# A change to a kernel

A Trainium2 kernel in raw Bass. Each change is traced through the code before it is run; then its result is given, and at the end why.

## The inputs

From the reference program:

~~~python
D_MODEL = 1024
BATCH = 1
SEQ = 512
DEPTH = 2
HEAD_DIM = 64
N_HEADS_A = 8
N_HEADS_B = 8
WIDTH_A = N_HEADS_A * HEAD_DIM
WIDTH_B = N_HEADS_B * HEAD_DIM
DILATED_CONFIGS = ((128, 1), (512, 4), (2048, 16))
SEG = 128
Q_BLOCK = 128
RET_HEADS = 4
RET_QK_DIM = D_MODEL // RET_HEADS
RET_V_DIM = 2 * D_MODEL // RET_HEADS
RET_CHUNK = 128
MLP_HIDDEN = 4 * D_MODEL
RMS_EPS = 1e-6
GN_EPS = 1e-6
EVEN_IN = 3 * WIDTH_A + 3 * WIDTH_B + N_HEADS_B
ODD_IN = 6 * D_MODEL
N_EVEN = (DEPTH + 1) // 2
N_ODD = DEPTH // 2
kernel_name = "hybrid_dilated_fox_retention_trunk"
_drawn_inputs = setup_inputs
def setup_inputs(seed: int = 0) -> dict:
    key = jax.random.key(seed)
    ks = jax.random.split(key, 12)
    f32 = jnp.float32
    out_scale = (2.0 * DEPTH) ** -0.5
    def dense(k, shape, fan_in, scale=1.0):
        return jax.random.normal(k, shape, f32) * (scale * fan_in ** -0.5)
    return {
        "x": jax.random.normal(ks[0], (BATCH, SEQ, D_MODEL), f32),
        "norm_mix_g": 1.0 + 0.02 * jax.random.normal(ks[1], (DEPTH, D_MODEL), f32),
        "norm_ffn_g": 1.0 + 0.02 * jax.random.normal(ks[2], (DEPTH, D_MODEL), f32),
        "even_w_in": dense(ks[3], (N_EVEN, D_MODEL, EVEN_IN), D_MODEL),
        "even_b_f": 2.0 + 0.5 * jax.random.normal(ks[4], (N_EVEN, N_HEADS_B), f32),
        "even_w_out": dense(ks[5], (N_EVEN, WIDTH_A + WIDTH_B, D_MODEL), WIDTH_A + WIDTH_B, out_scale),
        "odd_w_in": dense(ks[6], (N_ODD, D_MODEL, ODD_IN), D_MODEL),
        "odd_w_out": dense(ks[7], (N_ODD, 2 * D_MODEL, D_MODEL), 2 * D_MODEL, out_scale),
        "ffn_w_in": dense(ks[8], (DEPTH, D_MODEL, MLP_HIDDEN), D_MODEL),
        "ffn_w_out": dense(ks[9], (DEPTH, MLP_HIDDEN, D_MODEL), MLP_HIDDEN, out_scale),
        "final_g": 1.0 + 0.02 * jax.random.normal(ks[10], (D_MODEL,), f32),
    }
def setup_inputs(seed=0):
    import zlib
    import numpy as np
    out = dict(_drawn_inputs(seed))
    spreads = {}
    factors = {'norm_mix_g': 3.677, 'norm_ffn_g': 3.289, 'final_g': 2.927}
    for name, (base, spread) in spreads.items():
        noise = np.random.default_rng([zlib.crc32(name.encode()), seed]).standard_normal(out[name].shape)
        drawn = base * np.exp(spread * noise) if base else spread * noise
        out[name] = jnp.asarray(drawn.astype(out[name].dtype))
    for name, factor in factors.items():
        out[name] = (out[name] * factor).astype(out[name].dtype)
    return out
~~~

## The kernel

This version passes the check below. Parts that the changes do not touch are left out, as marked.

~~~python
from contextlib import ExitStack
import numpy as np
import concourse.bass as bass
from concourse import mybir
F32 = mybir.dt.float32
F32R = mybir.dt.float32r
BF16 = mybir.dt.bfloat16
ALU = mybir.AluOpType
ACT = mybir.ActivationFunctionType
P = 128
S = 512
D = 1024
TT = S // P
KT = D // P
HD = 64
WA = 512
NHEAD = 16
NFOX = 8
RH = 4
# ... lines 20 to 23 left out
NEG = -1e30
# ... lines 25 to 34 left out
PRODUCTS = ((0, True, (-1, 6), (-1, 2), (1, 0), False),
# ... lines 36 to 49 left out
USES = [("mlp", s, v) for s in range(2 * CHUNKS) for v in VALUES[s % 2]] + ODD_USES
# ... lines 51 to 65 left out
def load_tile(key):
    kind, n, part = key
    if kind in ("mlp", "vg"):
# ... lines 69 to 80 left out
def use_tile(key):
    kind, n, part = key
    if kind in ("mlp", "vg"):
# ... lines 84 to 115 left out
def e_bank(j):
    return j if j < 4 else j % 2
def e_first_job(n):
    return 4 * n + (1 if n >= 1 else 0)
# ... lines 120 to 124 left out
def e_aev(job):
    return job + 1 if job < GATE_JOB else job
STEPS = {7: [(0, None, None, None)],
# ... lines 128 to 140 left out
         22: [(11, 10, 9, None)],
         23: [(12, 11, 10, 4)],
         24: [(13, 12, 11, None), (14, 13, 12, 5), (15, 14, 13, None)]}
# ... lines 144 to 162 stand in the diff
    out_tiles = out.rearrange("b (t p) d -> (b t) p d", p=P)
    w_even = even_w_in[0]
    w_eout = even_w_out[0]
    w_odd = odd_w_in[0]
    w_oout = odd_w_out[0]
    with ExitStack() as ctx:
        def sb(name, shape, dt=F32):
            return ctx.enter_context(nc.sbuf_tensor(name, shape, dt))
        def sem(name):
            return ctx.enter_context(nc.semaphore(name))
# ... lines 173 to 180 left out
        arena_r = sb("arena_r", [P, 16, S], F32R)
        gain = sb("gain", [P, D])
        arena_at = nc.sbuf_base
        arena = sb("arena", [P, 10752])
        x_q = nc.alloc_sbuf_tensor_at("x_q", [P, TT * D], F32R, offset=x_at)
        arena_q = nc.alloc_sbuf_tensor_at("arena_q", [P, 10752], F32R, offset=arena_at)
        arena_f = nc.alloc_sbuf_tensor_at("arena_f", [P, KT * NFOX], F32, offset=arena_r_at)
        w_slots.append(nc.alloc_sbuf_tensor_at("w_raw", [P, 2, 4, 512], F32R, offset=raw_at + 4 * 4096))
        h_ops = nc.alloc_sbuf_tensor_at("h_ops", [P, 8, 2, 4, 256], F32R, offset=h_at)
        h_f = nc.alloc_sbuf_tensor_at("h_f", [P, 16384], F32, offset=h_at)
        ident = sb("ident", [P, P])
        ident_bf = sb("ident_bf", [P, P], BF16)
# ... lines 193 to 200 stand in the diff
        half_neg = sb("half_neg", [P, 1])
        gn_stats = sb("gn_stats", [P, 4, 6])
        gn_mv = sb("gn_mv", [P, 4, 2])
        gn_var = sb("gn_var", [P, 4])
# ... lines 205 to 223 stand in the diff
        junk = arena[:, 6656:7680]
        xn_start = h_f[:, 4096:6144].rearrange("p (s n) -> p s n", s=2)
        junk_start = arena[:, 8192:9216]
# ... lines 227 to 255 left out
        def residual_part(i, t):
            rows, cols = PRODUCTS[i][4]
# ... lines 258 to 260 left out
        def used(use):
            kind, n, part = USES[use]
# ... lines 263 to 274 left out
        rq_parts = arena_q[:, 4096:8192].rearrange("p (a w k n) -> p a w k n", a=2, w=2, k=2)
        att_parts = arena_q[:, 8192:10752].rearrange("p (a n) -> p a n", a=2)
        att_tmp = gain[:, :].rearrange("p (s n) -> p s n", s=2)
        y_sb = arena[:, 0:2048].rearrange("p (t n) -> p t n", t=TT)
        decay = arena[:, 2048:4096].rearrange("p (h n) -> p h n", h=RH)
        rv_parts = [arena_q[:, o:o + 2048].rearrange("p (t n) -> p t n", t=TT) for o in (4096, 6144)]
        rv_f = arena[:, 6144:8192].rearrange("p (t n) -> p t n", t=TT)
# ... lines 282 to 287 stand in the diff
        bank = [ctx.enter_context(nc.psum_tensor(f"bank{i}", [P, 512], F32)) for i in range(8)]
        raw_landed = [sem(f"raw_landed{c}") for c in range(4)]
        hi_split = sem("hi_split")
        lo_split = sem("lo_split")
        job_done = sem("job_done")
        aev = sem("aev")
        lev = sem("lev")
        dev = sem("dev")
        x_landed = [sem(f"x_landed{t}") for t in range(TT)]
        ident_landed = sem("ident_landed")
        const_landed = sem("const_landed")
# ... lines 299 to 312 left out
        xn_ready = sem("xn_ready")
# ... lines 314 to 317 left out
        gate_abs = sem("gate_abs")
        gate_min = sem("gate_min")
        gate_exp = sem("gate_exp")
# ... lines 321 to 339 stand in the diff
        m_hi = sem("m_hi")
        m_lo = sem("m_lo")
        t_made = {v: [sem(f"t_made_{v}_{half}") for half in range(2)] for v in (T1, T2, T3, T4)}
# ... lines 343 to 382 left out
        def _(sp):
            def load_x(t):
                sp.dma_start(x[:, t, :], x_tiles[t]).then_inc(x_landed[t], 16)
            def quarter(n, c, srcs):
# ... lines 387 to 390 left out
                for e, src in enumerate(srcs):
                    dst = raw[:, c, e, :]
                    if len(src.shape) == 3:
                        dst = dst.rearrange("p (w n) -> p w n", w=2)
                    sp.dma_start(dst, src).then_inc(raw_landed[c], 16)
# ... lines 396 to 411 left out
            sp.dma_start(ident[:, :], c_ident).then_inc(ident_landed, 16)
# ... lines 413 to 415 left out
            load_x(1)
            for c in range(2, 4):
                quarter(0, c, first[2 * c:2 * c + 2])
# ... lines 419 to 426 stand in the diff
            for n in range(1, PAN_O):
                panel(n, e_panel(n))
            sp.wait_ge(pv_done, NHEAD)
            for t in range(TT):
# ... lines 431 to 436 left out
            def tile_free(key, half):
                kind, n, part = key
# ... lines 439 to 473 left out
            def block_in(key):
                kind, n, part = key
                tile = load_tile(key)
                k, c = {B11: (0, 0), B21: (1, 0), "B12": (0, 1), B22: (1, 1), 0: (0, 0), 1: (1, 1)}[part]
                for half in range(2):
                    tile_free(key, half)
                    dst = raws[tile][:, 1024 * half:1024 * half + 1024].rearrange("p (k n) -> p k n", k=2)
                    if kind == "qk":
                        r0 = 512 * k + 256 * half
                        for kk in range(2):
                            src = w_odd[r0 + P * kk:r0 + P * kk + P, 0:2 * D].rearrange("p (w n) -> p w n", w=2)
# ... lines 485 to 495 left out
                    src = w[r0 + 256 * half:r0 + 256 * half + 256, c0:c0 + 512].rearrange("(k p) n -> p k n", p=P)
# ... lines 497 to 515 left out
        def _(pe):
            def turn_xn(norm, t):
                pe.wait_ge(xn_ready, 4 * norm + t + 1)
                for b in range(2):
# ... lines 520 to 524 left out
                    dst = bank[4 + 2 * (t % 2) + b]
# ... lines 526 to 615 left out
            def scores_unit(h, u):
                q = 3 * h + u
                ready = ((4 * h - 1), 4 * h, 4 * h + 1)[u]
                if ready > 0:
                    pe.wait_ge(logit_ready, ready)
                if u == 0:
                    pe.wait_ge(lev, e_lev(e_job_of(h // 2, 1)))
                dst = bank[2 + q % 2]
                col = 0
                head, st = h % 2, (h // 2) % 2
# ... lines 626 to 630 left out
                for tb in UNITS[u]:
                    n = P * (tb + 1)
                    tokens = slice(P * tb, P * tb + P)
                    pe.matmul(dst[:, col:col + n], q_stack[:, st, head, tokens], k_stack[:, st, head, 0:n],
                              start=True, stop=False)
                    mm = pe.matmul(dst[:, col:col + n], q_stack[:, st, head, tokens], k_lo[:, st, head, 0:n],
                                   start=False, stop=not fox)
                    if fox:
                        mm = pe.matmul(dst[:, col + n - P:col + n], ident_bf[:, :], causal_bf[:, :],
# ... lines 640 to 682 stand in the diff
                for k in ks:
                    if t == 0 and k % 2 == 0:
                        pe.wait_ge(lo_split, 4 * n + k // 2 + 1)
                    if j == e_first_job(6):
                        pe.wait_ge(oT_lo, k + 1)
                    for i, (a, b) in enumerate(PASSES):
                        mm = pe.matmul(bank[out_bank(j)][:, :], oT[a][:, k, P * t:P * t + P], panel_part(w, b, k),
# ... lines 690 to 692 left out
            def e_job_free(j):
                if j < 2:
                    return
                p = {29: 25, 30: 26}.get(j, j - 2)
# ... lines 697 to 703 stand in the diff
                    pe.wait_ge(dev, 1 + p - 24)
            def value_part(q, c):
                pe.wait_ge(lo_split, c + 1)
                pe.wait_ge(hT_lo, 2 * q + 1 + c // 2)
                for k in (2 * c, 2 * c + 1):
                    for i, (a, b) in enumerate(PASSES):
                        mm = pe.matmul(bank[e_bank(q)][:, :], hT[a][:, k, P * q:P * q + P], panel_part(1, b, k),
# ... lines 711 to 743 left out
            def k_tile(j, k):
                n = (j - 1) // 4
                q, w = j - e_first_job(n), (n + 1) % 2
                if n >= 6:
                    if k == 0 and j < 27:
                        e_job_free(j)
                    if k == 0 and j == 27:
                        pe.wait_ge(logit_ready, 4 * NHEAD)
# ... lines 752 to 758 left out
                    c = 256 * (q % 2) + P * (q // 2)
                    project(j, k, lambda k, a: panel_part(w, a, k)[:, c:c + P], lambda k, b: hT[b][:, k, :])
# ... lines 761 to 769 stand in the diff
                elif what == 2 and g is not None:
                    turn_prob(g, u)
# ... lines 772 to 779 left out
            last = STEPS[24]
# ... lines 781 to 799 left out
            def qk_part(h, q, part, tokens, waits):
                use = USE["qk", h, part]
                first = QK_BANK[q]
                for k in range(4):
                    if waits:
                        w_ready(use, k)
                    for i, (a, b) in enumerate(PASSES):
                        stat = w_slots[use_slot(use)][:, a, k, P * q:P * q + P]
                        if tokens is None:
                            mov, dst = h_ops[:, part:part + 3:2, b, k, :], bank[first][:, :].rearrange("p (t n) -> p t n", t=2)
                        else:
                            mov, dst = h_ops[:, part + 2 * tokens, b, k, :], bank[first][:, 256 * tokens:256 * tokens + 256]
# ... lines 812 to 857 left out
            def value_gate(h, i, tiles=range(2)):
# ... lines 859 to 863 left out
                for b in tiles:
# ... lines 865 to 878 left out
                    for k in range(4):
                        if b == 0:
                            w_ready(use, k)
                        for n, (p, q) in enumerate(PASSES):
                            mm = pe.matmul(bank[first + b][:, :], h_ops[:, H_BLOCK[op], p, k, P * b:P * b + P],
                                           w_slots[use_slot(use)][:, q, k, :],
                                           start=(i < 3 and k == 0 and n == 0), stop=(k == 3 and n == 2),
                                           skip_group_check=True)
# ... lines 887 to 960 left out
        def _(act):
# ... lines 962 to 986 left out
            def half_sum():
# ... lines 988 to 990 left out
                nc.scalar.activation(junk_end[:, 512:D], x[:, token_tile(4, TT - 1), 512:D], ACT.Square,
                                     accum_out=ssum[:, 0:1]).then_inc(half_square, 1)
# ... lines 993 to 999 left out
            def h_parts(norm, t):
                for b in range(2):
                    act.wait_ge(xnT_done, 8 * norm + 2 * t + b + 1)
                    src = bank[4 + 2 * (t % 2) + b][:, :].rearrange("p (k n) -> p k n", k=4)
# ... lines 1004 to 1069 left out
            def mlp(g):
                stage, last = 2 * g, g % CHUNKS == CHUNKS - 1
# ... lines 1072 to 1167 left out
            nc.scalar.activation(wf_stack[:, :, 0:32].rearrange("p k (a n) -> p k a n", a=4),
                                 wf.rearrange("p k (a n) -> p k a n", a=1).to_broadcast([P, KT, 4, NFOX]),
                                 ACT.Copy).then_inc(wf_hi, 1)
            def exps(h, tbs):
                for tb in tbs:
                    c = ORDER.index(tb)
# ... lines 1174 to 1196 stand in the diff
                for q in range(4):
                    j = e_first_job(n) + q
                    if n < 7:
                        split(n + 1, q, n % 2, e_first_job(n) if q == 0 else None)
                    elif q < 2:
                        w_hi(0, 0, q)
                    if kind == "v":
                        act.wait_ge(job_done, j + 1)
                        if i == 0:
# ... lines 1206 to 1212 stand in the diff
                        if pair >= 2:
                            act.wait_ge(score_done, 6 * (pair - 1))
                        st, src = pair % 2, bank[j % 2]
                        for head, own in enumerate(ROWS):
                            if which == 0:
                                last = nc.scalar.activation(q_stack[own, st, head, :], src[own, :], ACT.Copy,
                                                            scale=HD ** -0.5)
                            else:
                                for rows in ROWS:
                                    last = nc.scalar.activation(k_stack[rows, st, head, :], src[own, :], ACT.Copy)
                        last.then_inc(aev, 1)
# ... lines 1224 to 1239 left out
            def r_qk_hi(h, q):
                act.wait_ge(qk_done, 4 * h + q + 1)
                src = bank[QK_BANK[q]]
                nc.scalar.activation(rq_parts[:, 0, q // 2, q % 2, :], src[:, :], ACT.Copy).then_inc(qk_hi, 1)
            def r_att_hi(h, s):
                o, n = ATT_OFF[s], S - P * s
                act.wait_ge(att_prod, 4 * h + s + 1)
                nc.scalar.activation(att_parts[:, 0, o:o + n], att_tmp[:, s % 2, 0:n], ACT.Copy).then_inc(att_hi, 1)
# ... lines 1248 to 1252 left out
            def r_turn(h, k):
                act.wait_ge(yT_done, 4 * h + k + 1)
                act.wait_ge(rs_done, 4 * (h + 1) + 4)
                nc.scalar.activation(yT[0][:, k, :], bank[4 + k][:, :], ACT.Copy).then_inc(yT_hi, 1)
            def last_turn(t):
                act.wait_ge(yT_done, 4 * (RH - 1) + t + 1)
                nc.scalar.activation(yT_last[0][:, :, P * t:P * t + P],
                                     bank[4 + t][:, :].rearrange("p (k n) -> p k n", k=4), ACT.Copy).then_inc(yT_hi, 1)
            def vg_copy(h, n, b):
# ... lines 1262 to 1264 left out
                dst, first = ((rv_f[:, b, :], 2), (y_sb[:, 2 + b, :], 0), (y_sb[:, b, :], 0))[n]
                nc.scalar.activation(dst, bank[first + b][:, :], ACT.Copy).then_inc(vg_copied[n], 1)
            def r_v_hi(h, t):
                if t < 2:
                    act.wait_ge(vg_summed, 6 * h + t + 1)
                    src = rv_f[:, t, :]
                else:
                    act.wait_ge(p_done, use_done(USE["vg", h, T4], t - 2))
                    src = bank[t][:, :]
# ... lines 1274 to 1350 left out
        def _(dve):
# ... lines 1352 to 1363 left out
            def normed(norm, t):
# ... lines 1365 to 1372 left out
                for f in range(halves):
                    c = slice(f * D // halves, (f + 1) * D // halves)
                    nc.vector.scalar_tensor_tensor(out=xn_of(norm)[:, t % 2, c], in0=x[:, token_tile(norm, t), c], scalar=rstd[:, t:t + 1],
                                                   in1=gain[:, c], op0=ALU.mult, op1=ALU.mult).then_inc(xn_ready, 1)
            def hT_parts(norm, t):
                for b in range(2):
# ... lines 1379 to 1381 left out
                    nc.vector.tensor_tensor(hT[1][:, 4 * b:4 * b + 4, c:c + P],
                                            bank[4 + 2 * (t % 2) + b][:, :].rearrange("p (k n) -> p k n", k=4),
                                            hi, ALU.subtract).then_inc(hT_lo, 1)
            def h_parts(norm, t):
                for b in range(2):
                    if norm == 2 or t < 2 or b == 1:
# ... lines 1388 to 1391 left out
                        nc.vector.tensor_tensor(h_ops[:, block, 1, :, c:c + P], f32_block(norm, t, b),
                                                h_ops[:, block, 0, :, c:c + P].bitcast(F32),
                                                ALU.subtract).then_inc(hT_lo, 1)
            def residual(parity, f, t, jobs_done):
                dve.wait_ge(job_done, jobs_done)
                v = x[:, t, 512 * f:512 * f + 512]
                nc.vector.tensor_tensor(v, bank[parity][:, :], v, ALU.add).then_inc(dev, 1)
            def use_lo(key, half):
                use = USE[key]
                dve.wait_ge(m_hi, 2 * use + half + 1)
                nc.vector.tensor_tensor(w_flat(use_slot(use), 1, half),
                                        raws[use_tile(key)][:, 1024 * half:1024 * half + 1024],
                                        w_flat(use_slot(use), 0, half).bitcast(F32), ALU.subtract).then_inc(m_lo, 1)
# ... lines 1405 to 1419 left out
            split(0, 3, 1)
            norm_of(2)
            norm_of(3)
# ... lines 1423 to 1429 stand in the diff
            nc.vector.tensor_tensor(wf_stack[:, :, 32:GATE_COLS], wf, wf_stack[:, :, 0:NFOX].bitcast(F32),
                                    ALU.subtract).then_inc(wf_lo, 1)
            def logits(h, u):
# ... lines 1433 to 1442 stand in the diff
                col = 0
                for tb in UNITS[u]:
                    n = P * (tb + 1)
                    c = ORDER.index(tb)
                    tab = table[:, h % 2, S - n:S] if h < 8 else table[:, h % 2, 0:n]
                    nc.vector.tensor_tensor_reduce(
                        out=prob[:, h % 2, OFF[tb]:OFF[tb] + n], in0=bank[2 + (3 * h + u) % 2][:, col:col + n],
# ... lines 1450 to 1485 stand in the diff
                for q in range(4):
# ... lines 1487 to 1492 stand in the diff
                        st, src = pair % 2, bank[j % 2]
                        for head, own in enumerate(ROWS):
                            if which == 0:
                                last = nc.vector.scalar_tensor_tensor(
                                    out=q_stack[ROWS[1 - head], st, head, :], in0=src[own, :], scalar=HD ** -0.5,
                                    in1=q_stack[own, st, head, :].bitcast(F32), op0=ALU.mult, op1=ALU.subtract)
                            else:
                                last = nc.vector.tensor_tensor(k_lo[own, st, head, :], src[own, :],
                                                               k_stack[own, st, head, :].bitcast(F32), ALU.subtract)
                        last.then_inc(lev, 1)
# ... lines 1503 to 1523 left out
                if n == 0:
                    dve.wait_ge(gate_low, 1)
                    nc.vector.scalar_tensor_tensor(out=gate[:, 0, :], in0=bank[GATE_JOB % 2][0:NFOX, :],
                                                   scalar=bias_f[:, 0:1], in1=gate[:, 2, :], op0=ALU.add,
                                                   op1=ALU.add).then_inc(dev, 1)
                    dve.wait_ge(dev, 1)
                    nc.vector.scalar_tensor_tensor(out=gate[:, 1, :], in0=gate[:, 0, :], scalar=-1.0, in1=gate[:, 0, :],
                                                   op0=ALU.mult, op1=ALU.max).then_inc(gate_abs, 1)
# ... lines 1532 to 1534 left out
                    nc.vector.tensor_tensor_scan(negc, gate[:, 1, :], gate[:, 3, :], 0.0, ALU.add,
                                                 ALU.subtract).then_inc(negc_ready, 1)
            h_parts(1, TT - 1)
            def operand_sum(stage, count, which):
                a = a_blocks(stage)
                if which == S1:
                    nc.vector.tensor_tensor(s_tmp, a["21"], a["22"], ALU.subtract).then_inc(s_made, 1)
                elif which == S2:
                    dve.wait_ge(s_made, count + 1)
                    nc.vector.tensor_tensor(s_tmp, s_tmp, a["11"], ALU.subtract).then_inc(s_made, 1)
                elif which == S4:
                    dve.wait_ge(s_made, count + 2)
                    nc.vector.tensor_tensor(a["12"], a["12"], s_tmp, ALU.add).then_inc(s_made, 1)
                else:
                    dve.wait_ge(s_made, count + 3)
                    nc.vector.tensor_tensor(a["21"], a["11"], a["21"], ALU.subtract).then_inc(s_made, 1)
# ... lines 1551 to 1601 left out
            def mlp(g):
                stage, last, start = 2 * g, g % CHUNKS == CHUNKS - 1, 2 * (g // CHUNKS) + 1
# ... lines 1604 to 1752 left out
            def last_norm():
# ... lines 1754 to 1767 left out
                def turned_lo(t):
                    dve.wait_ge(yT_hi, 4 * h + t + 1)
                    nc.vector.tensor_tensor(yT_last[1][:, :, P * t:P * t + P],
                                            bank[4 + t][:, :].rearrange("p (k n) -> p k n", k=4),
                                            yT_last[0][:, :, P * t:P * t + P].bitcast(F32), ALU.subtract).then_inc(yT_lo, 1)
# ... lines 1773 to 1809 left out
            def r_v_lo(h, t):
                dve.wait_ge(v_hi, 4 * h + t + 1)
                src = rv_f[:, t, :] if t < 2 else bank[t][:, :]
# ... lines 1813 to 1907 left out
        def _(pool):
            nc.gpsimd.memset(arena[:, 10496:10752], 0.0).then_inc(zeros_made, 1)
            nc.gpsimd.memset(half_neg[:, :], -0.5).then_inc(half_made, 1)
            def load_gain(norm):
                if norm:
                    pool.wait_ge(xn_ready, 4 * norm)
                if norm in (2, 4):
                    pool.wait_ge(a_lo, 7 * (CHUNKS * (norm // 2) - 1) + 5)
                pool.dma_start(gain[:, :], gains[norm].to_broadcast([P, D])).then_inc(gain_landed, 16)
            def inv_std(norm, tiles=range(TT)):
                for t in tiles:
                    pool.wait_ge(var_ready, 4 * norm + t + 1)
                    nc.gpsimd.tensor_tensor(rstd[:, t:t + 1], var[:, t:t + 1], half_neg[:, :],
                                            ALU.pow).then_inc(rstd_ready, 1)
# ... lines 1922 to 1949 stand in the diff
            def weight_sum(kind, n, value):
                first, third, second, fourth = scheme_tiles(kind, n)
                count = sum_count(kind, n)
                for half in range(2):
# ... lines 1954 to 1957 left out
                    elif value == T3:
                        pool.wait_ge(m_landed[2 * fourth + half], LANDED[kind, n, B22])
                        pool.wait_ge(t_made[T1][half], count)
# ... lines 1961 to 1964 left out
                    else:
                        pool.wait_ge(t_made[T2][half], count)
# ... lines 1967 to 1984 left out
            pool.dma_start(decay, c_decay).then_inc(decay_landed, 16)
# ... lines 1986 to 1999 left out
_INS = ["x", "norm_mix_g", "norm_ffn_g", "even_w_in", "even_b_f", "even_w_out", "odd_w_in", "odd_w_out",
        "ffn_w_in", "ffn_w_out", "final_g"]
def constants():
    p = np.arange(P)[:, None]
    j = np.arange(S)[None, :]
    eye = np.eye(P, dtype=np.float32)
    causal = np.where(np.arange(P)[None, :] > p, NEG, 0.0).astype(np.float32)
# ... lines 2007 to 2018 stand in the diff
    nc = _bacc.Bacc("TRN2", target_bir_lowering=False, num_devices=1)
    arrays, args = {}, []
    for name, a in [(n, inputs[n]) for n in _INS] + list(constants().items()):
        a = np.ascontiguousarray(a)
# ... lines 2023 to 2025 left out
    negc_dram = nc.dram_tensor("negc_dram", (NFOX, S), F32, kind="Internal").ap()
# ... lines 2027 to 2029 left out
~~~

## The check

Each version is built for the chip and then run in the instruction-level simulator with its race detector on. The run must end, and the outputs must be finite and agree with the reference within bounds. A version can fail by a data race, a semaphore race, a deadlock, NaN or inf, wrong values, a read of memory that it has not written, or a refusal by the build. The simulator fills memory that was never written with NaN and refuses most reads of bytes that still belong to an earlier tile. The race detector takes semaphore waits and drains, with what follows from them, as order. Queue order serves between TensorE's matmuls and transposes, except in the row-tile case below; on another engine it does not order a compute instruction's write after an earlier compute instruction's read, whatever the distance. It also counts as data races, when nothing orders them, two engines on one PSUM bank and 32-partition quadrant, reads included; two matmuls from different row tiles of one tiling mode into one bank and quadrant; and two Pool instructions in which different Q7 cores both read or both write the same 16 partitions, the cores being counted from each operand's start partition. A wait on an engine's compute instruction covers its earlier compute instructions. Most reads of SBUF or PSUM bytes last written under another tensor's name are refused, padding included.

## Change 1, to the kernel above

~~~diff
--- before.py
+++ after.py
@@ -144,19 +144,19 @@
 TAIL = [(None, 15, 14, 6), (None, None, 15, None), (None, None, None, 7)]
 EARLY_KT = 6
 WARM_UP = 15
-PT_BY_SCALAR = (False, False, True)
 UNITS = ((3,), (2,), (1, 0))
 ORDER = (3, 2, 1, 0)
 OFF = {3: 0, 2: 512, 1: 896, 0: 1152}
-def pt_count(h, u):
-    mine = [v for v in range(3) if PT_BY_SCALAR[v] == PT_BY_SCALAR[u]]
-    return PT_BY_SCALAR[u], len(mine) * h + mine.index(u) + 1
+PLACE = {(0, 0): 0, (1, 0): 2, (2, 0): 4, (3, 0): 6, (1, 1): 1, (2, 1): 5, (3, 1): 9, (2, 2): 3, (3, 2): 7, (3, 3): 8}
+UNIT_PLACE = (6, 3, 0)
+UNIT_COLS = (512, 384, 384)
+KEY_PLACES = (slice(0, 7, 2), slice(1, 10, 4), slice(3, 8, 4), slice(8, 9, 1))
 def out_bank(j):
     return {27: 2, 28: 3}.get(j, j % 2)
 def out_order(h, j):
     return (j % 2, j // 2) if h == RH - 1 else (j // 4, j % 4)
 def trunk(nc, x_in, norm_mix_g, norm_ffn_g, even_w_in, even_b_f, even_w_out, odd_w_in, odd_w_out,
-          ffn_w_in, ffn_w_out, final_g, c_ident, c_causal, c_delta, c_lncount, c_decay, out, negc_dram):
+          ffn_w_in, ffn_w_out, final_g, c_ident, c_causal, c_table, c_decay, out, negc_dram):
     gains = [norm_mix_g[0:1, :], norm_ffn_g[0:1, :], norm_mix_g[1:2, :], norm_ffn_g[1:2, :],
              final_g.rearrange("(a d) -> a d", a=1)]
     x_tiles = x_in.rearrange("b (t p) d -> (b t) p d", p=P)
@@ -193,8 +193,8 @@
         causal_bf = sb("causal_bf", [P, P], BF16)
         bias_f = sb("bias_f", [NFOX, 1])
         negmax = sb("negmax", [P, 2, 4])
-        den = sb("den", [P, 2, 8])
-        rden = sb("rden", [P, 8])
+        den = sb("den", [P, 2, 4])
+        rden = sb("rden", [P, 2, 4])
         ssum = sb("ssum", [P, 4])
         var = sb("var", [P, 4])
         rstd = sb("rstd", [P, 4])
@@ -205,19 +205,17 @@
         gn_rstd = sb("gn_rstd", [P, 4])
         wf = arena_f[:, :].rearrange("p (k n) -> p k n", k=KT)
         wf_stack = arena_q[:, 4096 - GATE_COLS * KT:4096].rearrange("p (k n) -> p k n", k=KT)
-        v_sb = x[:, 0:2, :].rearrange("p a (b n) -> p (a b) n", b=2)
         q_stack = arena_q[:, 0:2048].rearrange("p (s h n) -> p s h n", s=2, h=2)
         k_stack = arena_q[:, 2048:4096].rearrange("p (s h n) -> p s h n", s=2, h=2)
         k_lo = x_q[:, 2 * D:4 * D].rearrange("p (s h n) -> p s h n", s=2, h=2)
         ROWS = (slice(0, HD), slice(HD, P))
         prob = arena[:, 4096:6656].rearrange("p (s n) -> p s n", s=2)
-        probT = arena[:, 6656:7936]
+        probT = [arena_q[:, o:o + 1280].rearrange("p (b n) -> p b n", n=P) for o in (6656, 8960)]
         table = arena[:, 7936:8960].rearrange("p (s n) -> p s n", s=2)
-        delta = arena[:, 8960:9472]
-        lncount = arena[:, 9472:9984]
-        o_sb = arena[:, 9984:10496]
+        o_sb = gain[:, 0:512]
+        o_low_sb = gain[0:HD, 512:1024]
         gate = arena[0:NFOX, 4096:6144].rearrange("p (s n) -> p s n", s=4)
-        negc = o_sb[0:NFOX, :]
+        negc = gain[0:NFOX, 512:1024]
         causal = table[:, 0, 0:P]
         zeros = arena[:, 10496:10752].bitcast(BF16)
         xn = arena[:, 4096:6144].rearrange("p (s n) -> p s n", s=2)
@@ -282,6 +280,13 @@
         ATT_OFF = (0, 512, 896, 1152)
         QK_BANK = (2, 3, 0, 1)
         oT = [arena_r[:, 0:8, :], arena_r[:, 8:16, :]]
+        def values_of(group, s):
+            if group == 0:
+                at = 6 if s < 2 else 14
+                part = arena_r[:, at:at + 2, 256 * (s % 2):256 * (s % 2) + 256]
+            else:
+                part = x_q[:, 0:2 * D].rearrange("p (a n) -> p a n", a=2)[:, :, 256 * s:256 * s + 256]
+            return part.rearrange("p a (h n) -> p a h n", h=2)
         yT = rv_parts
         yT_last = [h_ops[:, H_BLOCK[op]].rearrange("p q k n -> p (q k n)").rearrange("p (k n) -> p k n", k=4)
                    for op in (S1, S4)]
@@ -321,19 +326,19 @@
         gate_ln = sem("gate_ln")
         negc_ready = sem("negc_ready")
         negc_saved = sem("negc_saved")
-        table_tmp = sem("table_tmp")
-        table_ready = sem("table_ready")
-        bias_landed = [sem(f"bias_landed{i}") for i in range(2)]
+        table_landed = [sem(f"table_landed{i}") for i in range(2)]
         score_done = sem("score_done")
         logit_ready = sem("logit_ready")
         prob_ready = sem("prob_ready")
+        prob_normed = sem("prob_normed")
         ptT_done = sem("ptT_done")
-        pt_v = sem("pt_v")
-        pt_s = sem("pt_s")
+        pt_hi = sem("pt_hi")
+        pt_lo = sem("pt_lo")
+        v_lev = sem("v_lev")
         pv_done = sem("pv_done")
         rden_ready = sem("rden_ready")
-        o_norm = sem("o_norm")
-        oT_done = sem("oT_done")
+        o_low = sem("o_low")
+        o_sum = sem("o_sum")
         oT_hi = sem("oT_hi")
         oT_lo = sem("oT_lo")
         m_landed = [sem(f"m_landed{i}") for i in range(8)]
@@ -419,8 +424,7 @@
             load_x(2)
             load_x(3)
             with nc.allow_non_contiguous_dma(reason="eight biases, one a partition"):
-                for dst, src in ((causal, c_causal), (delta, c_delta), (lncount, c_lncount),
-                                 (bias_f[:, :], even_b_f.rearrange("a f -> f a"))):
+                for dst, src in ((causal, c_causal), (bias_f[:, :], even_b_f.rearrange("a f -> f a"))):
                     sp.dma_start(dst, src).then_inc(const_landed, 16)
             sp.dma_start(wf[:, :, :], w_even[:, 6 * WA:6 * WA + NFOX].rearrange("(k p) n -> p k n", p=P)
                          ).then_inc(wf_landed, 16)
@@ -640,43 +644,32 @@
                                        start=False, stop=True)
                     col += n
                 mm.then_inc(score_done, 1)
-            def pt_wait(h, u):
-                by_scalar, count = pt_count(h, u)
-                pe.wait_ge(pt_s if by_scalar else pt_v, count)
             def turn_prob(h, u):
                 q = 3 * h + u
-                pe.wait_ge(prob_ready, 4 * h + (1, 2, 4)[u])
+                pe.wait_ge(prob_normed, 4 * h + (1, 2, 4)[u])
                 if q >= 2:
-                    pt_wait((q - 2) // 3, (q - 2) % 3)
+                    pe.wait_ge(pt_lo, q - 1)
                 dst = bank[4 + q % 2]
-                col = 0
                 for tb in UNITS[u]:
                     for s in range(tb + 1):
-                        mm = pe.transpose(dst[:, col:col + P], prob[:, h % 2, OFF[tb] + P * s:OFF[tb] + P * s + P],
+                        c = P * (PLACE[tb, s] - UNIT_PLACE[u])
+                        mm = pe.transpose(dst[:, c:c + P], prob[:, h % 2, OFF[tb] + P * s:OFF[tb] + P * s + P],
                                           ident[:, :])
-                        col += P
                 mm.then_inc(ptT_done, 1)
             def gather_values(h):
-                if h % 2 == 0 and h >= 2:
-                    pe.wait_ge(o_norm, h // 2)
-                pe.wait_ge(aev, e_aev(e_first_job(0 if h < 8 else 4) + 3))
-                for u in range(3):
-                    pt_wait(h, u)
-                    for tb in UNITS[u]:
-                        for s in range(tb + 1):
-                            c = P * tb + HD * (h % 2)
-                            o = OFF[tb] + P * s
-                            mm = pe.matmul(bank[6][:, c:c + HD], probT[:, o:o + P],
-                                           v_sb[:, s, HD * (h % 8):HD * (h % 8) + HD],
-                                           start=(s == 0), stop=(s == tb))
+                pair, head = h // 2, h % 2
+                if h >= 2:
+                    pe.wait_ge(o_sum, h - 1)
+                pe.wait_ge(v_lev, 4 if h < 8 else 8)
+                pe.wait_ge(pt_lo, 3 * h + 3)
+                dst = bank[6 + head]
+                for part, rows in ((0, P), (1, HD)):
+                    for s in range(TT):
+                        v = values_of(pair % 4 // 2, s)[:, pair % 2, head, 0:rows]
+                        mm = pe.matmul(dst[0:rows, P * s:S], v, probT[part][:, KEY_PLACES[s], :],
+                                       start=(part == 0 and s == 0), stop=(part == 1 and s == TT - 1),
+                                       skip_group_check=True)
                 mm.then_inc(pv_done, 1)
-            def turn_output(pair):
-                pe.wait_ge(o_norm, pair + 1)
-                if pair:
-                    pe.wait_ge(oT_lo, pair)
-                for t in range(TT):
-                    mm = pe.transpose(bank[7][:, P * t:P * t + P], o_sb[:, P * t:P * t + P], ident[:, :])
-                mm.then_inc(oT_done, 1)
             def out_part(j, ks):
                 n = 6 + (j - e_first_job(6)) // 4
                 w, t = (n + 1) % 2, (j - e_first_job(6)) % 4
@@ -697,7 +690,7 @@
                 if p == GATE_JOB:
                     pe.wait_ge(dev, 1)
                 elif p < 4 or 17 <= p < 21:
-                    pe.wait_ge(aev, e_aev(p))
+                    pe.wait_ge(v_lev, p + 1 if p < 4 else p - 12)
                 elif p < 25:
                     pe.wait_ge(lev, e_lev(p))
                 else:
@@ -761,9 +754,8 @@
             def attention(h, g, v, pair, n):
                 u, what = n // 3, n % 3
                 if n == 9:
-                    if pair is not None:
-                        turn_output(pair)
-                elif what == 0 and h is not None:
+                    return
+                if what == 0 and h is not None:
                     scores_unit(h, u)
                 elif what == 1 and u == 0 and v is not None:
                     gather_values(v)
@@ -1174,23 +1166,32 @@
                     act.wait_ge(logit_ready, 4 * h + c + 1)
                     n = P * (tb + 1)
                     v = prob[:, h % 2, OFF[tb]:OFF[tb] + n]
-                    pair, k = h // 2, 2 * tb + h % 2
                     nc.scalar.activation(v, v, ACT.Exp, bias=negmax[:, h % 2, c:c + 1], scale=-1.0,
-                                         accum_out=den[:, pair % 2, k:k + 1]).then_inc(prob_ready, 1)
+                                         accum_out=den[:, h % 2, c:c + 1]).then_inc(prob_ready, 1)
+            def output_low(v):
+                act.wait_ge(pv_done, v + 1)
+                if v == 0:
+                    act.wait_ge(negc_saved, 16)
+                else:
+                    act.wait_ge(o_sum, v)
+                nc.scalar.activation(o_low_sb, bank[6 + v % 2][HD:P, :], ACT.Copy).then_inc(o_low, 1)
             def output_hi(pair):
-                act.wait_ge(oT_done, pair + 1)
-                nc.scalar.activation(oT[0][:, pair, :], bank[7][:, :], ACT.Copy).then_inc(oT_hi, 1)
-            def copy_turned(g, u):
+                act.wait_ge(o_sum, 2 * pair + 2)
+                nc.scalar.activation(oT[0][:, pair, :], o_sb, ACT.Copy).then_inc(oT_hi, 1)
+            def turned_hi(g, u):
                 act.wait_ge(ptT_done, 3 * g + u + 1)
-                o, n = OFF[UNITS[u][0]], (512, 384, 384)[u]
-                nc.scalar.activation(probT[:, o:o + n], bank[4 + (3 * g + u) % 2][:, 0:n],
-                                     ACT.Copy).then_inc(pt_s, 1)
+                b, n = UNIT_PLACE[u], UNIT_COLS[u]
+                nc.scalar.activation(probT[0][:, b:b + n // P, :],
+                                     bank[4 + (3 * g + u) % 2][:, 0:n].rearrange("p (b n) -> p b n", n=P),
+                                     ACT.Copy).then_inc(pt_hi, 1)
             def step(h, g, v, pair):
                 for u in range(3):
                     if h is not None:
                         exps(h, UNITS[u])
-                    if g is not None and PT_BY_SCALAR[u]:
-                        copy_turned(g, u)
+                    if g is not None:
+                        turned_hi(g, u)
+                    if u == 0 and v is not None:
+                        output_low(v)
                 if pair is not None:
                     output_hi(pair)
             for n, (kind, i) in enumerate(E_PANELS):
@@ -1206,7 +1207,10 @@
                             act.wait_ge(xn_ready, 2)
                         if i == 1:
                             act.wait_ge(pv_done, 8)
-                        nc.scalar.activation(v_sb[:, q, :], bank[e_bank(j)][:, :], ACT.Copy).then_inc(aev, 1)
+                        src = bank[e_bank(j)][:, :].rearrange("p (g a h n) -> p g a h n", g=2, a=2, h=2)
+                        for group in range(2):
+                            last = nc.scalar.activation(values_of(group, q)[:, :, :, 0:HD], src[:, group], ACT.Copy)
+                        last.then_inc(aev, 1)
                     if kind == "qk":
                         pair, which = 2 * i + q // 2, q % 2
                         act.wait_ge(job_done, j + 1)
@@ -1423,7 +1427,7 @@
             hT_parts(0, 2)
             hT_parts(0, 3)
             dve.wait_ge(ident_landed, 16)
-            dve.wait_ge(const_landed, 16 * 4)
+            dve.wait_ge(const_landed, 16 * 2)
             nc.vector.tensor_copy(ident_bf[:, :], ident[:, :]).then_inc(consts_made, 1)
             nc.vector.tensor_copy(causal_bf[:, :], causal).then_inc(consts_made, 1)
             dve.wait_ge(wf_hi, 1)
@@ -1433,10 +1437,7 @@
                 if h == 0 and u == 0:
                     dve.wait_ge(negc_ready, 1)
                 if u == 0:
-                    if h < 8:
-                        dve.wait_ge(table_ready, h + 1)
-                    else:
-                        dve.wait_ge(bias_landed[h % 2], 16 * ((h - 8) // 2 + 1))
+                    dve.wait_ge(table_landed[h % 2], 16 * (h // 2 + 1))
                 if h >= 2 and u == 0:
                     dve.wait_ge(pv_done, h - 1)
                 dve.wait_ge(score_done, 3 * h + u + 1)
@@ -1450,36 +1451,35 @@
                         in1=tab, scale=-1.0, scalar=BIG, op0=ALU.add, op1=ALU.min,
                         accum_out=negmax[:, h % 2, c:c + 1]).then_inc(logit_ready, 1)
                     col += n
-            def copy_turned(g, u):
-                dve.wait_ge(ptT_done, 3 * g + u + 1)
-                o, n = OFF[UNITS[u][0]], (512, 384, 384)[u]
-                nc.vector.tensor_copy(probT[:, o:o + n], bank[4 + (3 * g + u) % 2][:, 0:n]).then_inc(pt_v, 1)
-            def normalise(pair):
-                dve.wait_ge(prob_ready, 8 * (pair + 1))
-                if pair == 0:
-                    dve.wait_ge(negc_saved, 16)
-                if pair:
-                    dve.wait_ge(oT_done, pair)
-                    dve.wait_ge(o_norm, pair)
-                nc.vector.reciprocal(rden[:, :], den[:, pair % 2, :]).then_inc(rden_ready, 1)
-                dve.wait_ge(rden_ready, pair + 1)
-                dve.wait_ge(pv_done, 2 * (pair + 1))
-                nc.vector.tensor_tensor(o_sb.rearrange("p (k n) -> p k n", k=8),
-                                        bank[6][:, :].rearrange("p (k n) -> p k n", k=8),
-                                        rden[:, :].rearrange("p (k o) -> p k o", o=1).to_broadcast([P, 8, HD]),
-                                        ALU.mult).then_inc(o_norm, 1)
+            def turned_lo(g, u):
+                dve.wait_ge(pt_hi, 3 * g + u + 1)
+                b, n = UNIT_PLACE[u], UNIT_COLS[u]
+                nc.vector.tensor_tensor(probT[1][:, b:b + n // P, :],
+                                        bank[4 + (3 * g + u) % 2][:, 0:n].rearrange("p (b n) -> p b n", n=P),
+                                        probT[0][:, b:b + n // P, :].bitcast(F32), ALU.subtract).then_inc(pt_lo, 1)
+            def inverse(h, u):
+                dve.wait_ge(prob_ready, 4 * h + (1, 2, 4)[u])
+                c = slice(u, (1, 2, 4)[u])
+                nc.vector.reciprocal(rden[:, h % 2, c], den[:, h % 2, c]).then_inc(rden_ready, 1)
+            def output_sum(v):
+                dve.wait_ge(o_low, v + 1)
+                if v >= 2:
+                    dve.wait_ge(oT_lo, v // 2)
+                nc.vector.tensor_tensor(o_sb[ROWS[v % 2], :], bank[6 + v % 2][0:HD, :], o_low_sb, ALU.add).then_inc(o_sum, 1)
             def output_lo(pair):
                 dve.wait_ge(oT_hi, pair + 1)
-                nc.vector.tensor_tensor(oT[1][:, pair, :], bank[7][:, :], oT[0][:, pair, :].bitcast(F32),
+                nc.vector.tensor_tensor(oT[1][:, pair, :], o_sb, oT[0][:, pair, :].bitcast(F32),
                                         ALU.subtract).then_inc(oT_lo, 1)
             def step(h, g, v, pair):
                 for u in range(3):
                     if h is not None:
                         logits(h, u)
-                    if g is not None and not PT_BY_SCALAR[u]:
-                        copy_turned(g, u)
-                if v is not None and v % 2 == 1:
-                    normalise(v // 2)
+                    if g is not None:
+                        turned_lo(g, u)
+                    if h is not None:
+                        inverse(h, u)
+                    if u == 0 and v is not None:
+                        output_sum(v)
                 if pair is not None:
                     output_lo(pair)
             for n, (kind, i) in enumerate(E_PANELS):
@@ -1487,6 +1487,14 @@
                     j = e_first_job(n) + q
                     if kind != "out":
                         split(n + 1, q, n % 2)
+                    if kind == "v":
+                        dve.wait_ge(aev, e_aev(j))
+                        src = bank[e_bank(j)][:, :].rearrange("p (g a h n) -> p g a h n", g=2, a=2, h=2)
+                        for group in range(2):
+                            v = values_of(group, q)
+                            last = nc.vector.tensor_tensor(v[:, :, :, HD:P], src[:, group], v[:, :, :, 0:HD].bitcast(F32),
+                                                           ALU.subtract)
+                        last.then_inc(v_lev, 1)
                     if kind == "qk":
                         pair, which = 2 * i + q // 2, q % 2
                         dve.wait_ge(aev, e_aev(j))
@@ -1922,28 +1930,35 @@
             load_gain(0)
             pool.wait_ge(half_made, 1)
             inv_std(0)
-            load_gain(1)
             for head, own in enumerate(ROWS):
                 nc.gpsimd.memset(k_lo[ROWS[1 - head], :, head, :].bitcast(F32), 0.0).then_inc(k_zeros, 1)
                 pool.wait_ge(k_zeros, head + 1)
-            for h in range(8):
+            def load_table(h):
                 if h == 0:
                     pool.wait_ge(consts_made, 2)
                 if h >= 2:
                     pool.wait_ge(logit_ready, 4 * (h - 1))
-                nc.gpsimd.tensor_scalar(table[:, h % 2, :], delta, -(2.0 ** -(h + 1)), None,
-                                        ALU.mult).then_inc(table_tmp, 1)
-                pool.wait_ge(table_tmp, h + 1)
-                nc.gpsimd.tensor_tensor(table[:, h % 2, :], table[:, h % 2, :], lncount,
-                                        ALU.add).then_inc(table_ready, 1)
-                if h == 1:
-                    pool.wait_ge(negc_ready, 1)
-                    pool.dma_start(negc_dram, negc).then_inc(negc_saved, 16)
-            pool.wait_ge(negc_saved, 16)
-            for h in range(8, 16):
-                pool.wait_ge(logit_ready, 4 * (h - 1))
-                pool.dma_start(table[:, h % 2, :], negc_dram[h - 8:h - 7, :].to_broadcast([P, S])
-                               ).then_inc(bias_landed[h % 2], 16)
+                if h == 8:
+                    pool.wait_ge(negc_saved, 16)
+                src = c_table[h] if h < 8 else negc_dram[h - 8:h - 7, :].to_broadcast([P, S])
+                pool.dma_start(table[:, h % 2, :], src).then_inc(table_landed[h % 2], 16)
+            def prob_scale(h, u):
+                pool.wait_ge(rden_ready, 3 * h + u + 1)
+                for tb in UNITS[u]:
+                    v = prob[:, h % 2, OFF[tb]:OFF[tb] + P * (tb + 1)]
+                    c = ORDER.index(tb)
+                    nc.gpsimd.tensor_scalar(v, v, rden[:, h % 2, c:c + 1], None, ALU.mult).then_inc(prob_normed, 1)
+            load_table(0)
+            load_table(1)
+            pool.wait_ge(negc_ready, 1)
+            pool.dma_start(negc_dram, negc).then_inc(negc_saved, 16)
+            for h in range(NHEAD):
+                for u in range(3):
+                    prob_scale(h, u)
+                if h < NHEAD - 2:
+                    load_table(h + 2)
+            pool.wait_ge(oT_lo, NHEAD // 2)
+            load_gain(1)
             def add_tile(value, half, dst, src):
                 part = slice(1024 * half, 1024 * half + 1024)
                 pool.dma_start(raws[dst][:, part], raws[src][:, part], accum_op=ALU.add).then_inc(t_made[value][half], 16)
@@ -2007,12 +2022,13 @@
     dist = p + (S - P) - j
     count = (dist >= 0) * ((dist <= 128) * 1 + (dist % 4 == 0) + (dist % 16 == 0))
     lncount = np.where(count > 0, np.log(np.maximum(count, 1)), NEG).astype(np.float32)
+    slope = (-(2.0 ** -np.arange(1, NHEAD - NFOX + 1))).astype(np.float32)
+    table = np.maximum(dist, 0).astype(np.float32)[None] * slope[:, None, None] + lncount[None]
     gamma = 1.0 - 2.0 ** (-5.0 - np.arange(RH, dtype=np.float32))
     log_g = np.log(gamma.astype(np.float32)).astype(np.float64)
     rel = j - p
     decay = np.where(rel[:, None, :] >= 0, np.exp(log_g[None, :, None] * np.maximum(rel, 0)[:, None, :]), 0.0) / 16.0
-    return {"c_ident": eye, "c_causal": causal, "c_delta": np.maximum(dist, 0).astype(np.float32),
-            "c_lncount": lncount, "c_decay": decay.astype(np.float32)}
+    return {"c_ident": eye, "c_causal": causal, "c_table": table, "c_decay": decay.astype(np.float32)}
 def kernel(**inputs):
     import concourse.bacc as _bacc
     from concourse.bass_utils import run_bass_kernel_spmd as _run
~~~

### Trace

1. The diff in order.
- Constants: `PT_BY_SCALAR` and `pt_count` go; `PLACE`, `UNIT_PLACE`, `UNIT_COLS`, `KEY_PLACES` come.
- SBUF: `den` becomes [P,2,4] and `rden` [P,2,4]. `probT` becomes two float32r parts of `arena_q`, at 6656 and 8960. `o_sb`, `o_low_sb` and `negc` move into `gain`. V goes to `values_of`, in `arena_r` and `x_q`.
- Semaphores: `table_landed`, `prob_normed`, `pt_hi`, `pt_lo`, `v_lev`, `o_low`, `o_sum` replace the older ones.
- SP: two constant loads instead of four.
- PE: new `turn_prob` and `gather_values`, banks 6 and 7; `turn_output` goes; `e_job_free` waits on `v_lev`.
- ACT: `output_low`, new `output_hi`, `turned_hi`, V copied as a high part.
- DVE: `turned_lo`, `inverse`, `output_sum`, new `output_lo`, a low part of V.
- Pool: `load_table` by DMA, `prob_scale`, and `load_gain(1)` moved to the end. The host builds `c_table`.

2. Block layout. Unit 0 has tb=3: places 6, 9, 7, 8 less 6 give columns 0, 384, 128, 256. Unit 1 gives 4, 5, 3 less 3, hence 1, 2, 0. Unit 2 gives 2, 1, 0. `KEY_PLACES[0]` is 0,2,4,6, which are (0,0),(1,0),(2,0),(3,0). `slice(1,10,4)` is 1,5,9; `slice(3,8,4)` is 3,7; the last is 8. Each run has 4-s blocks, matching `P * s:S`. The layout agrees with itself.

3. Accumulation in `bank[6 + head]`. The first matmul, part 0 and s=0, has start=True over all 512 columns and 128 rows. By the Trainium skill's PSUM page that clears the bank over the written quadrants; the rest accumulate where the bit is set. Rows 0:64 collect high V times high and low probabilities, and rows 64:128 collect low V times high. `output_low` moves rows 64:128 to `gain[0:HD, 512:1024]`, and `output_sum` adds them to rows 0:64 with one PSUM input. Legal and meaningful.

4. Are the V bytes safe? Group 0 sits in `arena_r` rows 6, 7, 14, 15, which are also `oT` pairs 6 and 7. The last reader of group 0 is head 11 (pair 5, `pair % 4 // 2` = 0). `output_hi(6)` waits for `o_sum` 14, hence for head 13's sum, so the readers are finished. The second V panel starts after `act.wait_ge(pv_done, 8)`, and DVE's low part follows `aev`. `v_lev` counts 4 and 8; for p=17 the wait value 5 is right.

5. `rden` and `den` reuse. `inverse(h)` rewrites a half that `prob_scale(h-2)` read. `logits(h,0)` first waits `pv_done` h-1, which follows `pt_lo`, `ptT_done` and `prob_normed` of head h-2. `den` is rewritten by `exps(h)` after `logit_ready`, an increment later on DVE than `inverse(h-2)`. Both hold.

6. `gain` reuse. `negc` occupies `gain[0:8, 512:1024]`; `output_low(0)` waits `negc_saved` 16 before overwriting it. `load_gain(1)` waits `oT_lo` 8, after the last read of `o_sb`. The table buffer is refilled after `logit_ready` 4*(h-1), which covers all four row blocks of head h-2.

7. Does Pool block itself? It runs `prob_scale(h)` for three units, then `load_table(h+2)`, which waits for all logits of head h+1. Those logits need table h+1, loaded one turn earlier, and in their step `turned_lo(h,·)`, served by `prob_scale(h)` already issued. No cycle there.

8. `o_sb` has a single copy, so its reuse decides the next question. DVE's `output_sum(v)` says:
`if v >= 2: dve.wait_ge(oT_lo, v // 2)`.
Only `output_lo(pair)` raises `oT_lo` among the printed lines, by 1 a pair, and PE's `pe.wait_ge(oT_lo, k + 1)` in the output product reads it as one per pair. For v=10 the wait needs 5, so `output_lo(4)` must have completed.

9. Where does `output_lo(4)` stand on DVE's queue? The step for job 23 is `(12, 11, 10, 4)`: h=12, g=11, v=10, pair=4. The diff leaves this line as it is. In DVE's new `step`, at u=0 the calls are `logits(12,0)`, `turned_lo(11,0)`, `inverse(12,0)`, then `output_sum(10)`. Units 1 and 2 follow, and only after the loop comes `output_lo(pair)`, that is `output_lo(4)`.

10. Could an earlier step have given the fifth increment? Pair 4 is named in this step, leaving pairs 0 to 3 before it, a count of 4. So DVE waits for `oT_lo` ≥ 5 while the instruction that makes it 5 is behind that wait in the same queue. No other engine increments it in the printed code.

11. Is this one accident of the table? In job 24, `(14, 13, 12, 5)` has v=12 needing 6, supplied by `output_lo(5)` at that step's end. In `TAIL`, `(None, 15, 14, 6)` has v=14 needing 7, supplied by `output_lo(6)` at its end. The same pattern repeats; the steps for earlier even heads are left out, and the stop may come as early as v=2.

12. Why did the earlier order run? `normalise` was called only for odd v, so in the step (12,11,10,4) DVE wrote no output before `output_lo(4)`. The new code writes `o_sb` for an even head at u=0, one step too soon for the pair schedule. ACT does not help: its `output_hi(4)` also stands after its unit loop, and needs `turned_hi(11,2)`. PE's transposition for that unit waits `pt_lo` 34, that is `turned_lo(11,0)`, which DVE did issue, yet even `oT_hi` arriving would only release an `output_lo(4)` that DVE never reaches.

13. The remaining places. The gather matmul's 3-D moving operand with a 2-D output has equal element counts; whether the builder wants equal ranks, the Trainium skill does not say. Constant loads number two and the wait is `16 * 2`. Callers of `step` are on left-out lines, but the tuple order is fixed by the signature.

14. Weighing. The bank, table, `rden` and V accesses are closed by named waits. The self-wait on DVE is certain on every schedule: `output_sum(10)` precedes its own releaser `output_lo(4)`. The forecast is that the run stops, with DVE waiting on `oT_lo` and the other engines stalled behind it.

Verdict before the run: it deadlocks (chance of passing: 4 in 100).

### Result

The version read memory that it had not written, or went out of bounds.

~~~text
RuntimeError: Attempt to read data for sbuf tensor x (id: 10) accessed memory that's potentially conflicting with
  - x_q_49 (line 185, 
~~~

## Trying a fix

The message, cut after `line 185,`, reports a read of `x` (id 10) meeting bytes of `x_q_49`. `k_lo` is `x_q[:, 2 * D:4 * D]`, the bytes of x tiles 2 and 3. Pool zeroes half of it after `inv_std(0)`, when `normed(0, 3)` may still have to read x. Formerly `load_gain(1)` stood between and waited `xn_ready` 4; moving it to the end took that order away. The repair must restore the wait alone, since `gain` now holds the outputs. Steps 8 to 11 also find a self-wait that this stop hides: `output_sum(10)` needs `oT_lo` 5 before `output_lo(4)`. With one `o_sb`, both pair copies must precede the next head's sum, on ACT and on DVE.

~~~diff
--- before.py
+++ after.py
@@ -1191,8 +1191,8 @@
                     if g is not None:
                         turned_hi(g, u)
+                    if u == 0 and pair is not None:
+                        output_hi(pair)
                     if u == 0 and v is not None:
                         output_low(v)
-                if pair is not None:
-                    output_hi(pair)
             for n, (kind, i) in enumerate(E_PANELS):
                 for q in range(4):
@@ -1479,8 +1479,8 @@
                     if h is not None:
                         inverse(h, u)
+                    if u == 0 and pair is not None:
+                        output_lo(pair)
                     if u == 0 and v is not None:
                         output_sum(v)
-                if pair is not None:
-                    output_lo(pair)
             for n, (kind, i) in enumerate(E_PANELS):
                 for q in range(4):
@@ -1931,4 +1931,5 @@
             pool.wait_ge(half_made, 1)
             inv_std(0)
+            pool.wait_ge(xn_ready, 4)
             for head, own in enumerate(ROWS):
                 nc.gpsimd.memset(k_lo[ROWS[1 - head], :, head, :].bitcast(F32), 0.0).then_inc(k_zeros, 1)
~~~

`xn_ready` 4 follows all four reads of norm 0, so the zeros can no longer reach x early, and `inv_std(0)` has already supplied what those reads need. In the printed steps `output_hi(pair)` needs only sums of an earlier step, and `output_lo(pair)` then frees `o_sb` for the even head. The risk is a left-out step that names a pair together with its own odd head, or another early user of the moved V or `gain` bytes. Chance of passing: 72 in 100.

The patched version passed the check.

The pass bears out the wait before the memsets and the earlier pair copies together; no run tested a hunk alone, and the patched version was not run on a chip. The patch cures the fault. It keeps the change whole. The wait restores an order that the kernel had before, and the pair copies now come ahead of the remaining units' work. The steps on left-out lines evidently fit the new order.

## Why change 1 failed

The rule comes from the check: most reads of SBUF or PSUM bytes last written under another tensor's name are refused. Before the change the reads of `x` in norm 0 were protected from the memsets of `k_lo` by `pool.wait_ge(xn_ready, 4 * norm)` inside `load_gain(1)`, which held Pool until the norm had read every tile. `inv_std(0)` cannot do the same: its last wait precedes the read of the last tile, since `normed` uses the `rstd` that Pool has just made. On a chip the fault is real too: engines synchronise only through semaphores, so zeros can replace activations before the norm reads them.

The deadlock follows from queue order: DVE runs its instructions in order, so a wait whose releaser stands behind it never ends.

The trace in hindsight. Step 6 fell short. Its sentence on the moved call is true, but it tested the call only at its new place: "`load_gain(1)` waits `oT_lo` 8, after the last read of `o_sb`". It assumed that the call protected nothing but `gain`. Step 1 had recorded the move, and no step listed the wait inside the call or visited the memsets that now follow `inv_std(0)` directly. The body of `load_gain`, the definition of `k_lo` and the read of `x` in `normed` are all printed.

Step 7 also miscounts: `load_table(h + 2)` waits for `logit_ready` 4*(h+1), which is all logits of head h and not of head h+1. Its finding that Pool makes no cycle there stands.

The deciding steps for the second fault, 8 to 12, hold on recount. The run of the change stopped earlier, most likely at the norm, so the hang was never seen in a run, and the patched version has the wait and its releaser in the right order. Step 14's forecast, that the run stops with DVE waiting on `oT_lo`, was wrong, because the trace had missed the earlier fault.

To carry over. When a call is moved, list the waits inside it and check which later instructions on the same engine relied on them at the old place, especially writes through an alias of a buffer that another engine is still reading.
